# A change to a kernel

A Trainium2 kernel in raw Bass. Each change is traced through the code before it is run; then its result is given, and at the end why.

## The inputs

From the reference program:

~~~python
D_MODEL = 1024
BATCH = 1
SEQ = 512
DEPTH = 1
N_META = 16
EPS = 1e-6
DA_HEADS = 4
DA_HEAD_DIM = 64
DA_V_DIM = 2 * DA_HEAD_DIM
DA_WIDTH = DA_HEADS * DA_V_DIM
ROPE_THETA = 500000.0
ROPE_DIM = DA_HEAD_DIM // 4
Q_BLOCK = 128
GLA_HEADS = 4
GLA_DK = 64
GLA_DV = 128
GLA_WIDTH = GLA_HEADS * GLA_DV
GLA_GATE_RANK = 16
GLA_TAU = 16.0
GLA_CHUNK = 64
MIX_WIDTH = DA_WIDTH + GLA_WIDTH
IN_SIZES = (DA_HEADS * 2 * DA_HEAD_DIM, DA_HEADS * 2 * DA_HEAD_DIM, DA_WIDTH, GLA_HEADS * GLA_DK, GLA_HEADS * GLA_DK, GLA_WIDTH, GLA_WIDTH, GLA_GATE_RANK, GLA_GATE_RANK)
IN_WIDTH = sum(IN_SIZES)
PEER_HEADS = 8
PEER_NKEYS = 128
PEER_EXPERTS = PEER_NKEYS * PEER_NKEYS
PEER_KEY_DIM = 128
PEER_TOPK = 16
PEER_BLOCK = 256
POOL_WINDOWS = (2, 4, 8, 16)
N_POOL_GROUPS = 4
D_POOL = D_MODEL // 2
POOL_GROUP = D_POOL // N_POOL_GROUPS
N_HEADS = 8
D_LAT = D_MODEL // 8
N_IDX_HEADS = 8
D_IDX = 32
INDEX_SCALE = (N_IDX_HEADS ** -0.5) * (D_IDX ** -0.5)
ATTN_SCALE = D_LAT ** -0.5
def setup_inputs(seed=0):
    out = dict(first_inputs(seed))
    for name, value in second_inputs(seed + 1).items():
        if name != "x":
            out[name + "_2"] = value
    return out
def setup_inputs(seed=0):
    import zlib
    import numpy as np
    out = dict(_drawn_inputs(seed))
    spreads = {}
    factors = {'gla_norm_w': 2.697, 'b_gate_2': 8.0, 'kv_norm_g_2': 3.579}
    for name, (base, spread) in spreads.items():
        noise = np.random.default_rng([zlib.crc32(name.encode()), seed]).standard_normal(out[name].shape)
        drawn = base * np.exp(spread * noise) if base else spread * noise
        out[name] = jnp.asarray(drawn.astype(out[name].dtype))
    for name, factor in factors.items():
        out[name] = (out[name] * factor).astype(out[name].dtype)
    return out
~~~

## The kernel

This version passes the check below. Parts that the changes do not touch are left out, as marked.

~~~python
import collections
import itertools
import math
from contextlib import ExitStack
import numpy as np
import concourse.bass as bass
from concourse import mybir
F32 = mybir.dt.float32
F32R = mybir.dt.float32r
BF16 = mybir.dt.bfloat16
U32 = mybir.dt.uint32
ALU = mybir.AluOpType
ACT = mybir.ActivationFunctionType
AX = mybir.AxisListType
P = 128
# ... lines 16 to 18 left out
NT = T // P
META = 16
TM = META + T
# ... lines 22 to 29 left out
DA_HEADS, DA_DIM, DA_V = 4, 64, 128
# ... lines 31 to 36 left out
CONSTS = {}
def _const_layout():
    at = 0
    for name, width in (("ident", P), ("causal", P), ("causal_fill", P), ("iota", P), ("sum_f", P + 2),
# ... lines 41 to 47 left out
def const_table():
# ... lines 49 to 57 left out
    put("ident", np.eye(P, dtype=np.float32))
# ... lines 59 to 79 left out
class Chain:
# ... lines 81 to 90 left out
    def end_loop(self, turns):
        assert self.n - self.start == self.per_turn, (self.n - self.start, self.per_turn)
        self.n = self.start + self.per_turn * turns
        self.turn = None
SEMAPHORES = []
class Scope:
# ... lines 97 to 100 left out
    def sem(self, name):
        sem = self.nc.alloc_semaphore(f"{self.name}_{name}")
# ... lines 103 to 106 left out
class WeightRing:
# ... lines 108 to 125 left out
    def round_hi(self, act, n, slot, turn, width=BANK, rows=SLAB):
        act.wait_ge(self.landed[slot], (turn + 1) * 16)
        act.wait_ge(self.slot_free, n + 1)
        act.activation(self.hi[:, slot, :rows, :width], self.raw[:, slot, :rows, :width], ACT.Copy)\
# ... lines 130 to 146 left out
class Gemm:
    def __init__(self, s, ring, bank, name="", banks=NBANK):
        self.ring, self.bank, self.banks = ring, bank, banks
        self.tile_done, self.bank_free = s.sem(name + "tile_done"), s.sem(name + "bank_free")
        self.slab0, self.tile0 = ring.next, 0
    def plan(self, blocks, turns=1):
# ... lines 153 to 162 left out
        if turns > 1:
# ... lines 164 to 167 left out
        self.slab0 += turns * per[0]
        self.tile0 += turns * per[1]
# ... lines 170 to 223 left out
    def take(self, eng, b, use, turn=0):
# ... lines 225 to 254 left out
    def on_vector(self, dve, chain, use, front=None):
# ... lines 256 to 270 left out
class NormColumns:
    def __init__(self, s, rows, meta, gain_col, hi, lo, ident, bank, xs=None, junk=None,
# ... lines 273 to 276 left out
        self.meta, self.gain, self.hi, self.lo, self.ident, self.bank = meta, gain_col, hi, lo, ident, bank
# ... lines 278 to 286 left out
    def on_scalar(self, act, ready, between=None, after_1=None):
# ... lines 288 to 292 left out
        for k in range(KD):
            act.wait_ge(self.turned, k + 1)
            act.activation(self.hi[:, k, self.cols], self.bank[:, (k + self.turn) % NBANK, :], ACT.Copy,
# ... lines 296 to 328 left out
    def on_tensor(self, pe):
        def turn_token(t, k):
            last = pe.transpose(self.bank[:, (k + self.turn) % NBANK, t * P:(t + 1) * P],
                                self.xs[:, t, k * P:(k + 1) * P], self.ident)
            if t == NT - 1:
                last.then_inc(self.turned, 1)
        def turn_meta(b):
            for k in range(KD):
                last = pe.transpose(self.bank[:, b, k * META:(k + 1) * META],
                                    self.xs[0:META, NT, k * P:(k + 1) * P], self.ident[0:META, 0:META])
# ... lines 339 to 354 left out
def phase_project_1(nc, bank, const, io, life):
    with ExitStack() as ctx:
# ... lines 357 to 377 left out
        S = {n: s.sem(n) for n in names}
        lam_in, lam_prod, lam_sum, lam = (L[n] for n in ("lam_in", "lam_prod", "lam_sum", "lam"))
        ident = const[:, CONSTS["ident"][0]:CONSTS["ident"][1]]
        with ExitStack() as first:
            f = Scope(nc, first, "pn")
            h, junk = f.sb("h", [P, NT + 1, D]), f.sb("junk", [P, D])
            norm = NormColumns(f, h[:, 0:NT, :], h[0:META, NT, :], gain, xh, xl, ident, bank, xs=h, junk=junk,
# ... lines 385 to 452 left out
        def _(act):
# ... lines 454 to 472 left out
            for g in range(4):
                act.wait_ge(S["b_done"], g + 1)
                at_end = CHUNK - 1 if g < 2 else 0
                act.activation(ends[:, g, :], bank[:, SIDE + 1 + g % 2, :]
                               .rearrange("p (c i) -> p c i", i=CHUNK)[:, :, at_end], ACT.Copy)
# ... lines 478 to 488 left out
            for g in range(4):
                act.wait_ge(S["k_turned"], g + 1)
                act.activation(ksT[:, g, :, :].rearrange("p t c -> p (t c)"), bank[:, SIDE + 1 + g % 2, :], ACT.Copy)\
                    .then_inc(S["k_taken"], 1)
            act.wait_ge(S["k_turned"], 5)
            act.activation(kmT[:, :], bank[0:META, SIDE + 1, 0:GK], ACT.Copy).then_inc(S["k_taken"], 1)
            act.wait_ge(S["decayed"], 1)
            for i in range(4):
                round_to(v_b["slab0"] + i + 2)
                if i == 0:
                    act.wait_ge(S["kv_done"], 1)
                    for m in range(2):
                        last = act.activation(st[:, m, 0, :], bank[:, SIDE, m * GLA_DV:(m + 1) * GLA_DV], ACT.Copy,
                                              scale=decay_m[:, m:m + 1])
                    last.then_inc(S["kv_taken"], 1)
                for n in (2 * i, 2 * i + 1):
                    d, cp, half = chunk_units[n]
                    act.wait_ge(S["kv_done"], n + 2)
                    for j in range(2):
                        for m in range(2):
# ... lines 509 to 512 left out
                            last = act.activation(st[:, g, to, :],
                                                  bank[:, SIDE + (n + 1) % 3, (j * 2 + m) * GLA_DV:(j * 2 + m + 1) * GLA_DV],
                                                  ACT.Copy, scale=decay[:, g, ch:ch + 1])
# ... lines 516 to 522 left out
        def _(pe):
# ... lines 524 to 560 left out
            for g in range(4):
# ... lines 562 to 564 left out
                for t in range(NT):
                    last = pe.transpose(bank[:, SIDE + 1 + g % 2, t * P:(t + 1) * P], ks[:, g, t * P:(t + 1) * P], ident)
# ... lines 567 to 569 left out
            for m in range(2):
                last = pe.transpose(bank[0:META, SIDE + 1, m * P:(m + 1) * P], km[:, m, :], ident)
# ... lines 572 to 746 left out
            dve.sem_inc(S["states"], 1)
            def take_output(u):
                t, hp = u // 2, u % 2
                dve.wait_ge(S["o_done"], u + 1)
                out = L["mix_g"][:, t, :].rearrange("p (m hp v) -> p m hp v", m=2, hp=2)[:, :, hp, :]
                dve.tensor_copy(out, bank[:, SIDE + u % 3, 0:2 * GLA_DV].rearrange("p (m v) -> p m v", m=2))\
                    .then_inc(S["o_taken"], 1)
            for u in range(4):
                take_output(u)
            take(gr_b)
            dve.wait_ge(S["lam_landed"], 16 * 4)
            dve.wait_ge(S["norm_w_landed"], 16)
            for n in range(2):
                chain(dve.tensor_tensor(lam_prod[:, n, :], lam_in[:, 2 * n, :], lam_in[:, 2 * n + 1, :], ALU.mult))
            dve.tensor_reduce(lam_sum[:, :], lam_prod[:, :, :], AX.X, ALU.add).then_inc(S["lam_done"], 1)
            for u in range(4, 8):
                take_output(u)
            dve.wait_ge(S["lam_exp"], 1)
            chain(dve.tensor_tensor(lam[:, 0:1], lam[:, 1:2], lam[:, 0:1], ALU.subtract))
            chain(dve.tensor_scalar(lam[:, 0:1], lam[:, 0:1], -LAM_INIT, None, ALU.add))
def first_slab(i):
    return (i + KD // 2 // SLAB) % (KD // SLAB)
def phase_diff_attention(nc, bank, const, io, life):
    with ExitStack() as ctx:
        s = Scope(nc, ctx, "da")
        q, k, km, v, vm, mix, mix_g, gr = (life[n] for n in ("q", "k", "k_m", "v", "v_m", "mix", "mix_g", "gr"))
        qT = s.sb("qT", [P, DA_HEADS, T])
        kT = s.sb("kT", [P, DA_HEADS, TM])
        norm_w, sq, lam = life["norm_w"], s.sb("sq", [P, NT * GLA_HEADS, GLA_DV]), life["lam"]
        ss, root = s.sb("ss", [P, NT * GLA_HEADS]), s.sb("root", [P, NT * GLA_HEADS])
        p = s.sb("p", [P, 2, 2, TM])
        a = s.sb("a", [P, 2, TM])
        aT = s.sb("aT", [P, 2, T])
        aTm = s.sb("aTm", [META, 2, P])
        nmax, total, inv = s.sb("nmax", [P, 4]), s.sb("total", [P, 4]), s.sb("inv", [P, 4])
        q_ready, k_ready = s.sem("q_ready"), s.sem("k_ready")
        squared, mean, rooted = s.sem("squared"), s.sem("mean"), s.sem("rooted")
        q_turned, k_turned = s.sem("q_turned"), s.sem("k_turned")
        scored, maxed, exped, pair_done = s.sem("scored"), s.sem("maxed"), s.sem("exped"), s.sem("pair_done")
        diffed, a_turned, aT_ready = s.sem("diffed"), s.sem("a_turned"), s.sem("aT_ready")
        o_done, o_taken = s.sem("o_done"), s.sem("o_taken")
        vec, own_squared = s.sem("vector_steps"), s.sem("own_squared")
        ident = const[:, CONSTS["ident"][0]:CONSTS["ident"][1]]
        turns = [(hd, t) for hd in range(DA_HEADS) for t in range(NT)]
        def pair(r, c):
            return 2 * c
        def scores_of(r, c):
            return bank[:, pair(r, c):pair(r, c) + 2, :].rearrange("p b n -> p (b n)")[:, 0:TM]
        O_BANK, M_BANK, W_BANK = 4, 5, 6
        LINEAR_FROM = 4
        block = s.block()
        ring, out_ss = life["ring"], life["out_ss"]
        @block.sync
        def _(sp):
            for n in range(SLOTS):
                ring.load(sp, n, n, weight_slab(io["w_out"], first_slab(n), 0))
        @block.gpsimd
        def _(pool):
            ring.open_raw(pool)
            for n in range(SLOTS - 1):
                ring.take_lo(pool, n, n)
        @block.scalar
        def _(act):
            for hd in range(DA_HEADS):
                act.wait_ge(q_turned, hd + 1)
                act.activation(qT[:, hd, :], bank[:, hd, :], ACT.Copy, scale=DA_DIM ** -0.5).then_inc(q_ready, 1)
            act.activation(sq[:, :, :].rearrange("p (t h) v -> p t h v", t=NT),
                           mix_g[:, :, :].rearrange("p t (h v) -> p t h v", h=GLA_HEADS), ACT.Square)\
                .then_inc(squared, 1)
            for r in range(len(turns) + 5):
                if r >= 5:
                    hd, t = turns[r - 5]
                    act.wait_ge(o_taken, r - 4)
                    act.activation(sq[:, 0, :], mix[:, t, hd * DA_V:(hd + 1) * DA_V], ACT.Square,
                                   accum_out=out_ss[:, t * DA_HEADS + hd:t * DA_HEADS + hd + 1]).then_inc(own_squared, 1)
                    act.wait_ge(own_squared, r - 4)
                if 6 <= r < 6 + SLOTS - 1:
                    ring.round_hi(act, r - 6, r - 6, 0)
                if 3 <= r < len(turns) + 3:
                    e = r - 3
# ... lines 827 to 833 stand in the diff
                    act.activation(root[:, :], ss[:, :], ACT.Sqrt).then_inc(rooted, 1)
                if r < len(turns):
                    for c in range(2):
                        u = 2 * r + c
                        act.wait_ge(maxed, u + 1)
                        if r >= 2:
                            act.wait_ge(diffed, r - 1)
                        act.activation(p[:, r % 2, c, :], scores_of(r, c), ACT.Exp,
                                       bias=nmax[:, u % 4:u % 4 + 1], accum_out=total[:, u % 4:u % 4 + 1])\
                            .then_inc(exped, 1)
        @block.tensor
        def _(pe):
            def columns(b, hd, src, turned):
                for t in range(NT):
                    last = pe.transpose(bank[:, b, t * P:(t + 1) * P], src[:, t, hd * P:(hd + 1) * P], ident)
                last.then_inc(turned, 1)
            ring.open_slots(pe)
            for hd in range(DA_HEADS):
                columns(hd, hd, q, q_turned)
                columns(DA_HEADS + hd, hd, k, k_turned)
            pe.wait_ge(q_ready, 1)
            for hd in range(DA_HEADS):
                last = pe.transpose(bank[:, 0, hd * META:(hd + 1) * META], km[:, hd * P:(hd + 1) * P],
                                    ident[0:META, 0:META])
            last.then_inc(k_turned, 1)
            pe.wait_ge(q_ready, DA_HEADS)
            pe.wait_ge(k_ready, DA_HEADS + 1)
            def score(r, c):
                hd, t = turns[r]
                u = 2 * r + c
                if r:
                    pe.wait_ge(exped, u - 1)
                cc = slice(c * DA_DIM, (c + 1) * DA_DIM)
                b = pair(r, c)
                pe.matmul(bank[:, b, :], qT[cc, hd, t * P:(t + 1) * P], kT[cc, hd, 0:BANK],
                          start=True, stop=True)
                pe.matmul(bank[:, b + 1, 0:TM - BANK], qT[cc, hd, t * P:(t + 1) * P],
# ... lines 871 to 878 stand in the diff
                last.then_inc(a_turned, 1)
            def weigh_values(e):
                hd = turns[e][0]
                pe.wait_ge(aT_ready, e + 1)
                if e:
                    pe.wait_ge(o_taken, e)
                o = bank[:, O_BANK, 0:DA_V]
                pe.matmul(o, aTm[:, e % 2, :], vm[:, hd * DA_V:(hd + 1) * DA_V], start=True, stop=False)
                for kt in range(NT):
                    last = pe.matmul(o, aT[:, e % 2, kt * P:(kt + 1) * P],
                                     v[:, kt, hd * DA_V:(hd + 1) * DA_V], start=False, stop=kt == NT - 1)
                last.then_inc(o_done, 1)
# ... lines 891 to 902 stand in the diff
            for hd in range(DA_HEADS):
                dve.wait_ge(k_turned, hd + 1)
                dve.tensor_copy(kT[:, hd, META:TM], bank[:, DA_HEADS + hd, :]).then_inc(k_ready, 1)
            dve.wait_ge(k_turned, DA_HEADS + 1)
            dve.tensor_copy(kT[:, :, 0:META],
                            bank[:, 0, 0:DA_HEADS * META].rearrange("p (h m) -> p h m", m=META))\
                .then_inc(k_ready, 1)
            def norm_sums():
                dve.wait_ge(squared, 1)
                chain(dve.tensor_reduce(ss[:, :], sq[:, :, :], AX.X, ALU.add))
                dve.tensor_scalar(ss[:, :], ss[:, :], 1.0 / GLA_DV, EPS, ALU.mult, ALU.add).then_inc(mean, 1)
            def weigh_linear(r):
                n, t = r, r // GLA_HEADS
                o = mix_g[:, t, r % GLA_HEADS * GLA_DV:(r % GLA_HEADS + 1) * GLA_DV]
                last = dve.scalar_tensor_tensor(o, o, root[:, n:n + 1], norm_w[:, :], ALU.mult, ALU.mult)
                if r % GLA_HEADS == GLA_HEADS - 1:
                    chain(last)
                    dve.tensor_tensor(mix_g[:, t, :], mix_g[:, t, :], gr[:, t, :], ALU.mult)
            def take_output(e):
                hd, t = turns[e]
                dve.wait_ge(o_done, e + 1)
                dve.tensor_copy(mix[:, t, hd * DA_V:(hd + 1) * DA_V], bank[:, O_BANK, 0:DA_V])\
                    .then_inc(o_taken, 1)
            def maximum(r, c):
                u = 2 * r + c
                dve.wait_ge(scored, u + 1)
                if u >= 4:
                    dve.wait_ge(exped, u - 3)
                dve.tensor_reduce(nmax[:, u % 4:u % 4 + 1], scores_of(r, c), AX.X, ALU.max, negate=True)\
                    .then_inc(maxed, 1)
            for r in range(len(turns) + 4):
                if r >= 4:
                    take_output(r - 4)
                if r < len(turns):
                    maximum(r, 0)
                if 1 <= r <= len(turns):
                    e = r - 1
                    o = 2 * (e % 2)
                    dve.wait_ge(exped, 2 * e + 2)
                    if e >= 2:
                        dve.wait_ge(a_turned, e - 1)
                    chain(dve.reciprocal(inv[:, o:o + 2], total[:, o:o + 2]))
                    dve.tensor_scalar(a[:, e % 2, :], p[:, e % 2, 0, :], inv[:, o:o + 1], None, ALU.mult)
                    chain(dve.tensor_tensor(inv[:, o + 1:o + 2], inv[:, o + 1:o + 2], lam[:, 0:1], ALU.mult))
                    dve.scalar_tensor_tensor(a[:, e % 2, :], p[:, e % 2, 1, :], inv[:, o + 1:o + 2],
                                             a[:, e % 2, :], ALU.mult, ALU.add).then_inc(diffed, 1)
                if r < len(turns):
                    maximum(r, 1)
                if r == 0:
                    norm_sums()
                if r == LINEAR_FROM:
                    dve.wait_ge(rooted, 1)
                    chain(dve.reciprocal(root[:, :], root[:, :]))
                if LINEAR_FROM <= r:
                    weigh_linear(r - LINEAR_FROM)
class TurnColumns:
    def __init__(self, s, source, hi, lo, ident, bank, name="t_"):
        self.source, self.hi, self.lo, self.ident, self.bank = source, hi, lo, ident, bank
        self.turned, self.hi_done, self.done = s.sem(name + "turned"), s.sem(name + "hi"), s.sem(name + "done")
    def on_tensor(self, pe, ks):
        for k in ks:
            for t in range(NT):
                last = pe.transpose(self.bank[:, 4 + k % 4, t * P:(t + 1) * P], self.source(k, t), self.ident)
            last.then_inc(self.turned, 1)
    def on_scalar(self, act, ks):
        for k in ks:
            act.wait_ge(self.turned, k + 1)
            act.activation(self.hi[:, k, :], self.bank[:, 4 + k % 4, :], ACT.Copy).then_inc(self.hi_done, 1)
    def on_vector(self, dve, ks):
        for k in ks:
            dve.wait_ge(self.hi_done, k + 1)
            dve.tensor_tensor(self.lo[:, k, :], self.bank[:, 4 + k % 4, :], self.hi[:, k, :].bitcast(F32), ALU.subtract)\
                .then_inc(self.done, 1)
PEER_H, PEER_KEYS, PEER_K = 8, 128, 16
HP = 2 * PEER_H
def phase_mix_out(nc, bank, const, io, life):
    dead = list(SEMAPHORES)
    SEMAPHORES.clear()
    SEMAPHORES.extend(life["ring_sems"])
    with ExitStack() as ctx:
# ... lines 983 to 994 left out
        ident = const[:, CONSTS["ident"][0]:CONSTS["ident"][1]]
# ... lines 996 to 1000 left out
        turn = TurnColumns(s, source, xh, xl, ident, bank)
# ... lines 1002 to 1083 left out
def place(nc, name, at, shape, dt=F32):
    with ExitStack() as over:
        if at:
            over.enter_context(nc.sbuf_tensor(f"below_{name}", [P, at], F32))
        return over.enter_context(nc.sbuf_tensor(name, shape, dt))
Programs = collections.namedtuple("Programs", "sync gpsimd scalar tensor vector ahead")
def phase_peer(nc, bank, const, io, life):
    with ExitStack() as ctx:
        s = Scope(nc, ctx, "pe")
        h = life["h"]
        K, B = PEER_K, HP // 4
# ... lines 1095 to 1105 left out
        ident = const[:, CONSTS["ident"][0]:CONSTS["ident"][1]]
# ... lines 1107 to 1119 left out
        with ExitStack() as first:
# ... lines 1121 to 1135 left out
            norm = NormColumns(f, h, None, gain, xh, xl, ident, bank, gain_landed=gain_landed, turn=A_BANK)
# ... lines 1137 to 1149 left out
        S = {n: s.sem(n) for n in names}
# ... lines 1151 to 1291 left out
        def on_scalar(act, ahead):
            def split_hi(i):
# ... lines 1294 to 1296 left out
                act.activation(wh[:, i % RING, :], raw[:, i % RAW, :], ACT.Copy).then_inc(S["w_hi"], 1)
            def take_item(i):
                kind, n = stream[i]
                act.wait_ge(S["item_done"], i + 1)
                if kind == "query":
                    if n >= 2:
                        act.wait_ge(S["scored"], n - 1)
                    act.activation(qT[:, n % 2, :], bank[:, A_BANK + i % 2, :], ACT.Copy).then_inc(S["taken"], 1)
# ... lines 1305 to 1308 left out
            def take_scores(n):
# ... lines 1310 to 1313 left out
                act.activation(sc[:, b % 2, :, :].rearrange("p (t i) k -> p t i k", i=4)[:, :, i, :],
                               bank[:, S_BANK + n % 2, :].rearrange("p (t k) -> p t k", t=NT), ACT.Copy)\
# ... lines 1316 to 1319 left out
            def take_spread(g):
# ... lines 1321 to 1324 left out
                act.activation(slices[:, piece % 2, :, n:n + SPREAD].rearrange("p i n -> p n i"),
                               bank[:, G_BANK + g % 4, :].rearrange("p (n i) -> p n i", n=SPREAD), ACT.Copy)\
                    .then_inc(S["spread_taken"], 1)
            def split_hidden(n):
# ... lines 1329 to 1333 left out
                act.activation(hh[:, n % 4, :], a_in[:, n % 4, :], ACT.Copy).then_inc(S["h_hi"], 1)
# ... lines 1335 to 1351 left out
        def on_tensor(pe):
# ... lines 1353 to 1374 left out
            def turn_picks():
                pe.wait_ge(S["picked"], B)
                pe.wait_ge(S["hot_used"], B)
                for j in range(3):
                    last = pe.transpose(bank[:, G_BANK + j, 0:P], pick[:, NT - 1, j, :], ident)
# ... lines 1380 to 1414 left out
        def on_vector(dve, ahead, own, weigh):
# ... lines 1416 to 1447 left out
            def number_lanes():
                dve.tensor_tensor(cell_f[:, 0, :], ident, iota, ALU.mult)
# ... lines 1450 to 1617 left out
        self.banks, self.before = {}, {}
# ... lines 1619 to 1647 left out
def phase_second(nc, bank, io, life):
    with ExitStack() as ctx:
# ... lines 1650 to 1656 left out
        B = 2 * X
# ... lines 1658 to 1670 left out
        score = over("score", B + 18688, [P, NT, TM])
# ... lines 1672 to 1713 left out
        S = {n: s.sem(n) for n in names}
        w_landed = [s.sem(f"w_landed{k}") for k in range(RAW)]
        taken_by = {"act": S["act_taken"], "dve": S["dve_taken"]}
        ident = const[:, CONSTS["ident"][0]:CONSTS["ident"][1]]
# ... lines 1718 to 1723 left out
        norm_2 = NormColumns(Scope(nc, ctx, "s2b"), h, None, gain_2, fh, fl, ident, bank, xs_2, junk_2,
# ... lines 1725 to 1733 left out
        I_BANK, C_BANK, M_BANK = 4, 6, 7
        SC_BANK, T_BANK, O_BANK, PM_BANK = 4, 6, 7, 3
# ... lines 1736 to 1843 left out
        def split_hi(act, i):
# ... lines 1845 to 1847 left out
            act.activation(wh[:, i % RING, 0:width(i)], raw[:, i % RAW, 0:width(i)], ACT.Copy)\
# ... lines 1849 to 1852 left out
        def on_scalar(act):
            def take(i):
# ... lines 1855 to 1867 left out
                elif kind == "weigh":
                    act.activation(wiT[:, :], got[0:IDX_H, :], ACT.Copy).then_inc(S["act_taken"], 1)
                else:
# ... lines 1871 to 1875 left out
                    if len(banks) == 2:
                        act.activation(dst[:, 0:HM], got[:, 0:HM], ACT.Copy)
                        act.activation(dst[:, HM:TM], bank[:, banks[1], 0:HM], ACT.Copy).then_inc(S["act_taken"], 1)
                    else:
                        act.activation(dst, got, ACT.Copy).then_inc(S["act_taken"], 1)
# ... lines 1881 to 1888 left out
            def attend(n):
                if n >= 4:
# ... lines 1891 to 1893 left out
                    act.activation(oh[:, hd, t * P:(t + 1) * P], bank[:, O_BANK, 0:P], ACT.Copy)\
                        .then_inc(S["o_hi"], 1)
                if 3 <= n <= NP + 2:
# ... lines 1897 to 1901 left out
                    act.activation(pTm[:, e % 2, :], bank[0:META, PM_BANK, 0:P], ACT.Copy)
                    act.activation(pT[:, e % 2, 0:(t + 1) * P], bank[:, T_BANK, 0:(t + 1) * P], ACT.Copy)\
# ... lines 1904 to 1939 left out
            for k in range(2):
                for t in range(2):
                    act.activation(xs[:, t, halves[k]], xg[:, t, halves[k]], ACT.Copy, scale=rstd[:, 1, t:t + 1])\
                        .then_inc(S["scaled_a"], 1)
            for k in range(KD):
                act.wait_ge(S["x_turned"], k + 1)
                act.activation(xh[:, k, tokens], bank[:, k, :], ACT.Copy, scale=gain[:, k:k + 1]).then_inc(S["x_hi"], 1)
            act.wait_ge(S["small_landed"], 16 * 5)
            for i in range(N):
# ... lines 1949 to 1963 left out
                if i == at["q", 4]:
                    act.wait_ge(S["c_back"], 1)
                    act.activation(cT[:, META:TM], bank[:, C_BANK, :], ACT.Copy)
                    act.activation(cT[:, 0:META], bank[:, M_BANK, 0:META], ACT.Copy).then_inc(S["c_ready"], 1)
                if i == MIX_AT:
                    act.wait_ge(S["summed"], len(units))
                    for g in range(POOL_GROUPS):
                        act.wait_ge(S["mixed"], g + 1)
                        act.activation(ph[:, g, :], bank[:, 4 + g, :], ACT.Copy, scale=scale[:, g:g + 1])\
                            .then_inc(S["mixed_hi"], 1)
                if i == at["yb", 0]:
                    act.wait_ge(S["conv_done"], 1)
                    act.wait_ge(S["o_lo"], NP)
                    act.activation(vh[:, :, :], conv, ACT.Copy).then_inc(S["conv_hi"], 1)
                if kind == "yc":
                    for d in (2 * n, 2 * n + 1):
                        act.wait_ge(S["summed_c"], d + 1)
                        act.activation(mh[:, d, :], m_sum[:, d, :], ACT.Copy).then_inc(S["m_hi"], 1)
# ... lines 1982 to 1984 left out
                if kind == "up":
                    act.wait_ge(S["hidden"], n + 1)
                    act.activation(ah[:, n, :], hid[:, n % 2, :], ACT.Copy).then_inc(S["a_hi"], 1)
            last_stats.on_scalar(act, lambda e, t: e.wait_ge(S["h_done"], NT + t + 1))
        def on_tensor(pe):
# ... lines 1990 to 2074 left out
            def attend(n):
# ... lines 2076 to 2092 left out
                if 2 <= n <= NP + 1:
# ... lines 2094 to 2098 left out
                    pe.transpose(bank[0:META, PM_BANK, 0:P], p[:, e % 3, 0:META], ident)
                    for kt in range(t + 1):
                        last = pe.transpose(bank[:, T_BANK, kt * P:(kt + 1) * P],
                                            p[:, e % 3, META + kt * P:META + (kt + 1) * P], ident)
# ... lines 2103 to 2115 left out
            def turn_half(e):
                pe.wait_ge(S["scaled_a"], 2 * (e + 1))
                pe.wait_ge(S["scaled_v"], 2 * (e + 1))
                for k in range(e * PART, (e + 1) * PART):
                    for t in range(NT):
                        last = pe.transpose(bank[:, k, t * P:(t + 1) * P], xs[:, t, k * P:(k + 1) * P], ident)
                    last.then_inc(S["x_turned"], 1)
            turn_half(0)
            for i in range(N):
# ... lines 2125 to 2137 left out
                if i == 0:
                    pe.wait_ge(S["scaled_m"], 1)
                    for k in range(KD):
                        last = pe.transpose(bank[:, I_BANK, k * META:(k + 1) * META],
                                            xs[0:META, NT, k * P:(k + 1) * P], ident[0:META, 0:META])
                    last.then_inc(S["x_turned"], 1)
                if i == at["q", 0]:
                    pe.wait_ge(S["act_taken"], plan.count[at["weigh", 0]])
                    for t in range(NT):
                        pe.transpose(bank[:, C_BANK, t * P:(t + 1) * P], craw[:, META + t * P:META + (t + 1) * P],
                                     ident)
                    pe.transpose(bank[0:META, M_BANK, 0:P], craw[:, 0:META], ident)
                    for t in range(NT):
                        last = pe.transpose(bank[:, M_BANK, P + t * IDX_H:P + (t + 1) * IDX_H],
                                            wiT[:, t * P:(t + 1) * P], ident[0:IDX_H, 0:IDX_H])
                    last.then_inc(S["c_turned"], 1)
                if i == at["q", 3]:
                    pe.wait_ge(S["c_done"], NT + 1)
                    for t in range(NT):
                        pe.transpose(bank[:, C_BANK, t * P:(t + 1) * P], c[:, t, :], ident)
                    pe.transpose(bank[:, M_BANK, 0:META], cm[:, :], ident[0:META, 0:META]).then_inc(S["c_back"], 1)
# ... lines 2159 to 2182 left out
        def on_vector(dve):
            chain = Chain(dve, S["vector_steps"])
            def index_sum(n):
                t, hd = units[n]
                dve.wait_ge(S["relued"], n + 1)
                got, acc = rel[:, n % 2, 0:seen(t)], score[:, t, 0:seen(t)]
# ... lines 2189 to 2194 left out
            def own_scores():
                dve.wait_ge(S["summed"], len(units))
                for t in range(NT):
                    own = score[:, t, META + t * P:seen(t)]
                    last = dve.tensor_tensor(own, own, causal, ALU.mult)
                chain(last)
                for t in range(NT):
                    own = score[:, t, META + t * P:seen(t)]
                    last = dve.tensor_tensor(own, own, causal_fill, ALU.add)
                chain(last)
            def strike_8():
                for t in range(NT):
                    last = dve.max(best[:, t, :], score[:, t, 0:seen(t)])
                chain(last)
                for t in range(NT):
                    work = score[:, t, 0:seen(t)]
                    last = dve.match_replace(work, best[:, t, :], work, NEG)
                chain(last)
            def make_bias():
                for t in range(NT):
                    last = dve.tensor_scalar(bias[:, t, 0:seen(t)], score[:, t, 0:seen(t)], 2 * NEG / 3, 1.0,
# ... lines 2216 to 2330 left out
            for i in range(N):
# ... lines 2332 to 2342 left out
                if i == at["q", 1]:
                    dve.wait_ge(S["c_turned"], 1)
                    dve.tensor_scalar(wi[:, :, :],
                                      bank[:, M_BANK, P:P + NT * IDX_H].rearrange("p (t h) -> p t h", t=NT),
                                      INDEX_SCALE, None, ALU.mult).then_inc(S["wi_ready"], 1)
                    dve.tensor_copy(cm[:, :], bank[0:META, M_BANK, 0:P])
# ... lines 2349 to 2401 left out
        bank = whole.enter_context(nc.psum_tensor("bank", [P, NBANK, BANK], F32))
# ... lines 2403 to 2516 left out
~~~

## The check

Each version is built for the chip and then run in the instruction-level simulator with its race detector on. The run must end, and the outputs must be finite and agree with the reference within bounds. A version can fail by a data race, a semaphore race, a deadlock, NaN or inf, wrong values, a read of memory that it has not written, or a refusal by the build. The simulator fills memory that was never written with NaN and refuses most reads of bytes that still belong to an earlier tile.

## Change 1, to the kernel above

~~~diff
--- before.py
+++ after.py
@@ -827,7 +827,7 @@
                     act.wait_ge(a_turned, e + 1)
                     if e >= 2:
                         act.wait_ge(o_done, e - 1)
-                    act.activation(aTm[:, e % 2, :], bank[0:META, M_BANK, 0:P], ACT.Copy)
+                    act.activation(aTm[:, e % 2, :], bank[0:META, M_BANK, e % 2 * P:(e % 2 + 1) * P], ACT.Copy)
                     act.activation(aT[:, e % 2, :], bank[:, W_BANK + e % 2, :], ACT.Copy).then_inc(aT_ready, 1)
                 if r == 1:
                     act.wait_ge(mean, 1)
@@ -871,8 +871,9 @@
                           kT[cc, hd, BANK:TM], start=True, stop=True).then_inc(scored, 1)
             def turn_weights(e):
                 pe.wait_ge(diffed, e + 1)
-                pe.wait_ge(aT_ready, e)
-                pe.transpose(bank[0:META, M_BANK, 0:P], a[:, e % 2, 0:META], ident)
+                if e >= 2:
+                    pe.wait_ge(aT_ready, e - 1)
+                pe.transpose(bank[0:META, M_BANK, e % 2 * P:(e % 2 + 1) * P], a[:, e % 2, 0:META], ident)
                 for kt in range(NT):
                     last = pe.transpose(bank[:, W_BANK + e % 2, kt * P:(kt + 1) * P],
                                         a[:, e % 2, META + kt * P:META + (kt + 1) * P], ident)
@@ -891,12 +892,12 @@
             for r in range(len(turns) + 3):
                 if r < len(turns):
                     score(r, 0)
+                if 2 <= r <= len(turns) + 1:
+                    turn_weights(r - 2)
+                if r < len(turns):
+                    score(r, 1)
                 if r >= 3:
                     weigh_values(r - 3)
-                if r < len(turns):
-                    score(r, 1)
-                if 2 <= r <= len(turns) + 1:
-                    turn_weights(r - 2)
         @block.vector
         def _(dve):
             chain = Chain(dve, vec)
~~~

### Trace

1. The diff, hunk by hunk.
- Hunk 1, ScalarE: the copy into `aTm[:, e % 2, :]` reads `bank[0:META, M_BANK, e % 2 * P:(e % 2 + 1) * P]`. `M_BANK` is bank 5.
- Hunk 2, TensorE `turn_weights(e)`: `pe.wait_ge(aT_ready, e)` becomes `pe.wait_ge(aT_ready, e - 1)` for `e >= 2`, and the meta transpose writes the alternating column half of bank 5.
- Hunk 3, TensorE order per round: `score(r, 0)`, `turn_weights(r - 2)`, `score(r, 1)`, `weigh_values(r - 3)`. It touches `exped`, `scored`, `diffed`, `aT_ready`, `a_turned`, `o_taken`, `o_done` and banks 0 to 7.

2. Shapes. `P` = 128, so even turns use columns 0:128 of bank 5 and odd turns 128:256, partitions 0:16. Writer and reader use the same `e % 2`. The reader waits `a_turned >= e + 1`, which is raised on the last transpose of `turn_weights(e)`. The bytes are written before they are read and lie within 2 KiB. There are 4 heads × `NT` = 4, so 16 turns.

3. What does the looser wait still guard? `aT_ready` rises once per turn, on the `aT` copy that follows the `aTm` copy. `aT_ready >= e - 1` means the copies of turns 0 to e−2 are done. Turn e−2 is the last user of bank `W_BANK + e % 2` (6 or 7) and of the same half of bank 5. The byte-level reuse is covered, and banks 6 and 7 alternate, so they are safe.

4. Is ScalarE's read of bank 5 for turn e−1 ordered with TensorE's write of bank 5 for turn e? Both halves lie in bank 5, partitions 0 to 15, one quadrant. The Trainium skill, "PSUM — Partial Sum Buffer", states that two engines in one bank and quadrant collide even at disjoint columns, and that guards must go by bank and quadrant. The old `wait_ge(aT_ready, e)` gave that order. Another chain is needed now.

5. TensorE's waits before `turn_weights(e)`, in round r = e + 2:
- `score(e + 2, 0)`: u = 2e + 4, waits `exped >= 2e + 3`, that is Exp of (e+1, c=0).
- `diffed >= e + 1`: VectorE raises it after `exped >= 2e + 2`.
- `aT_ready >= e - 1`.
- The previous round's `weigh_values(e - 2)`: `aT_ready >= e - 1` and `o_taken >= e - 2`.
- The previous round's `score(e + 1, 1)`: `exped >= 2e + 2`.

ScalarE copies turn e−1 in its round e + 2 (`e = r - 3`), after both Exps of round e + 1. The strongest wait, `exped >= 2e + 3`, points into ScalarE round e + 1, before that copy. VectorE's `diffed` for turn e comes in its round e + 1, behind `take_output(e - 3)` and `maximum(e + 1, 0)`. Neither depends on the copy of turn e−1.

6. The other direction: the copy of turn e−1 waits `a_turned >= e`, `o_done >= e - 2` and, for r ≥ 5, `o_taken >= e - 2`. `a_turned >= e` is raised by `turn_weights(e - 1)`, and `weigh_values(e - 3)` is issued in round e. All of these precede `turn_weights(e)`, so the copy need not follow the write.

7. First trips. For e = 1, TensorE round 3 waits `exped >= 5` and `diffed >= 2`, with no `aT_ready` wait, then writes bank 5, columns 128:256. ScalarE round 3 waits `a_turned >= 1` and reads bank 5, columns 0:128. `weigh_values(0)` with `aT_ready >= 1` now comes after that transpose, where before the change it came ahead of it. The pair is unordered. The middle trip e = 8 waits `aT_ready >= 7` while the copy of turn 7 raises it to 8. The last trip e = 15 waits 14 against 15. The gap is present on every turn from 1.

8. Deadlock? TensorE round r needs `diffed >= r - 1` before `score(r, 1)`. VectorE round r − 1 raises it after `take_output(r - 5)` (`o_done >= r - 4`, TensorE round r − 2), `maximum(r - 1, 0)` and `exped >= 2r - 2`. All come from earlier rounds. `weigh_values(r - 3)` needs `aT_ready >= r - 2`, from ScalarE round r. That round waits `a_turned >= r - 2`, `o_done >= r - 4` and `o_taken >= r - 4`, which VectorE gives at the start of its round r − 1. `score(r, 1)` needs `exped >= 2r`, from ScalarE round r − 1. No cycle forms.

9. Remaining buffers. `a[:, e % 2]` is rewritten behind `a_turned >= e - 1`. `aT` and `aTm` are rewritten behind `o_done >= e - 1`. Bank 4 stays behind `o_taken >= e`. The accumulation group in bank 4 is still issued contiguously. Each semaphore keeps a single incrementing engine.

10. Weighing. No byte is shared by the unordered pair, so values could survive a check by address alone. The check names a PSUM bank conflict as a data race, and nothing orders TensorE's write and ScalarE's read of bank 5, quadrant 0, from turn 1 onward. Deadlock, unwritten reads and build refusals were traced and closed. The forecast is a data race on `M_BANK`, first between `turn_weights(1)` and the `aTm` copy of turn 0.

Verdict before the run: it fails with a data race (chance of passing: 12 in 100).

### Result

The version failed with a data race.

~~~text
PsumBankConflict: PSUM bank conflict (core 0): Activation READ(bank) and the earlier PE WRITE(bank) both use PSUM bank 5, partitions 0-31, and nothing orders them: the earlier instruction is PE instruction #1121 and engine Activation is only synchronized with PE instructions through #1118.
Prior Instruction I-2290 :  PE Matmult wait:S[da_diffed]>=2 out=[dt.float32@bank_set+2688:[[4096, 16], [1, 128]]] in=[dt.float32@b1c_const_set:[[2452, 128], [1, 128]], dt.float32@da_a_set+528:[[1056, 128], [1, 16]]] start_tensor_calc=True stop_tensor_calc=True is_transpose=True tile_size=(128, 32) tile_position=(0, 0) 
Current Instruction I-2026 : ACT Activation wait:S[da_a_turned]>=1 out=[dt.float32@da_aTm_set:[[256, 16], [1, 128]]] in=[dt.float32@bank_set+2560:[[4096, 16], [1, 128]], 0, 1, 0] func=ActivationFunctionType.Copy 
~~~

## Trying a fix

Steps 4, 5 and 7 found it: PE #1121 is `turn_weights(1)`'s meta transpose (offset 2688), and Activation, reading offset 2560, is synchronized only through #1118, the end of `score(2, 1)`. The bank 5 write alone needs `aT_ready >= e`; banks 6 and 7 can keep the looser wait.

~~~diff
--- before.py
+++ after.py
@@ -874,8 +874,9 @@
                 if e >= 2:
                     pe.wait_ge(aT_ready, e - 1)
-                pe.transpose(bank[0:META, M_BANK, e % 2 * P:(e % 2 + 1) * P], a[:, e % 2, 0:META], ident)
                 for kt in range(NT):
-                    last = pe.transpose(bank[:, W_BANK + e % 2, kt * P:(kt + 1) * P],
-                                        a[:, e % 2, META + kt * P:META + (kt + 1) * P], ident)
+                    pe.transpose(bank[:, W_BANK + e % 2, kt * P:(kt + 1) * P],
+                                 a[:, e % 2, META + kt * P:META + (kt + 1) * P], ident)
+                pe.wait_ge(aT_ready, e)
+                last = pe.transpose(bank[0:META, M_BANK, e % 2 * P:(e % 2 + 1) * P], a[:, e % 2, 0:META], ident)
                 last.then_inc(a_turned, 1)
             def weigh_values(e):
~~~

ScalarE's bank 5 read for turn e−1 now precedes TensorE's bank 5 write for turn e, while the wide transposes still run ahead. The meta transpose comes last and carries `a_turned`, so both copies stay guarded. The new wait needs ScalarE round e + 2, whose copy needs only TensorE rounds up to e + 1, so no cycle forms. The remaining risk is a second conflict hidden by the first, or an ordering in left-out lines; both look small. Chance of passing: 92 in 100.

The patched version passed the check.

The pass confirms that ordering the bank 5 write after `aT_ready >= e` cures the race, with no deadlock or second fault behind it; the patched version was not run on a chip. The reorder and the looser wait on banks 6 and 7 stay. Given up is the overlap of the meta transpose with the copies of turn e−1; `score(e + 2, 1)`, issued behind it, waits too. The alternating columns in bank 5 no longer serve a purpose.

## Why change 1 failed

The rule, from the message and the Trainium skill, "PSUM — Partial Sum Buffer": two engines are kept apart by bank and quadrant, not by address. Before the change `pe.wait_ge(aT_ready, e)` protected bank 5, and so did `weigh_values(e - 1)`, issued earlier in the same round with the same wait.

A chip would be harmed when the two overlap in time: that page reports a collision error and wrong read data even at disjoint columns.

The trace in hindsight. Steps 4, 5 and 7 decided it: step 4 applied the bank-and-quadrant rule, step 5 found no chain from the copy to the write, and step 7 named the first pair.

Step 10 says that the check names a PSUM bank conflict as a data race; the printed check does not name bank conflicts, and only the result shows that it counts one as a data race.

`NT` = 4 in step 2 rests on the left-out `T`, inferred from SEQ = 512. The failing version stopped at the race, so its freedom from deadlock was not run; the patched version, which adds one wait and issues the meta transpose last, did run to the end.

To carry over. When a wait is loosened because a PSUM buffer now alternates, check that the two halves lie in different banks or quadrants; column halves of one bank and quadrant still need the write of turn e and another engine's read of turn e−1 ordered against each other, one way or the other. Here the read comes first.
